# A change to a kernel

A Trainium2 kernel in raw Bass. Each change is traced through the code before it is run; then its result is given, and at the end why.

## The inputs

From the reference program:

~~~python
D_MODEL = 1024
BATCH = 1
SEQ = 512
DEPTH = 1
HEAD_DIM = 64
NSA_HEADS = 8
NSA_KV_GROUPS = 2
SWA_HEADS = 8
SWA_KV_GROUPS = 2
FOX_HEADS = 8
MIX_WIDTH = 8 * HEAD_DIM
N_BRANCH = 3
Q_BLOCK = 128
CMP_LEN = 32
CMP_STRIDE = 16
CMP_HIDDEN = 256
SLC_LEN = 64
SLC_TOPK = 8
NSA_WINDOW = 256
SWA_WINDOW = 128
N_BUCKETS = 32
MAX_DISTANCE = 128
D_FF = 256 * ((8 * D_MODEL // 3 + 255) // 256)
CONV_WIDTH = 3
RMS_EPS = 1e-6
NEG_INF = -1e30
FORCE_SCORE = 1e9
N_QK_GAINS = 6
KV_A = NSA_KV_GROUPS * HEAD_DIM
KV_B = SWA_KV_GROUPS * HEAD_DIM
IN_SPLITS = (
    ('a_q', NSA_HEADS * HEAD_DIM), ('a_kc', KV_A), ('a_vc', KV_A), ('a_ks', KV_A), ('a_vs', KV_A),
    ('a_kw', KV_A), ('a_vw', KV_A), ('a_gate', NSA_HEADS * 3),
    ('b_q', SWA_HEADS * HEAD_DIM), ('b_k', KV_B), ('b_v', KV_B),
    ('c_q', FOX_HEADS * HEAD_DIM), ('c_k', FOX_HEADS * HEAD_DIM), ('c_v', FOX_HEADS * HEAD_DIM),
    ('c_f', FOX_HEADS),
    ('merge', N_BRANCH * D_MODEL),
)
DEPTH_2 = 2
def setup_inputs(seed=0):
    out = dict(first_inputs(seed))
    for name, value in second_inputs(seed + 1).items():
        if name != "x":
            out[name + "_2"] = value
    return out
def setup_inputs(seed=0):
    import zlib
    import numpy as np
    out = dict(_drawn_inputs(seed))
    spreads = {}
    factors = {'qk_gain': 2.922,
     'sinks': 7.727,
     'conv_b': 3.78,
     'b_ada_2': 2.752,
     'q_scale_2': 8.0,
     'k_scale_2': 8.0,
     'sgu_ln_g_2': 25.069,
     'sgu_ln_b_2': 25.059,
     'b_spatial_2': 25.528,
     'w_branch_a_2': 3.224}
    for name, (base, spread) in spreads.items():
        noise = np.random.default_rng([zlib.crc32(name.encode()), seed]).standard_normal(out[name].shape)
        drawn = base * np.exp(spread * noise) if base else spread * noise
        out[name] = jnp.asarray(drawn.astype(out[name].dtype))
    for name, factor in factors.items():
        out[name] = (out[name] * factor).astype(out[name].dtype)
    return out
~~~

## The kernel

This version passes the check below. Parts that the changes do not touch are left out, as marked.

~~~python
from contextlib import ExitStack
import numpy as np
import concourse.bass as bass
from concourse import mybir
F32 = mybir.dt.float32
R32 = mybir.dt.float32r
ACT = mybir.ActivationFunctionType
ALU = mybir.AluOpType
AX = mybir.AxisListType
P = 128
T = 512
TT = T // P
D = 1024
DK = D // P
HD = 64
# ... lines 16 to 20 left out
FH = FT // 2
N_CMP = 31
CMP_HID = 256
L_TAB = 384
LAYERS = 2
# ... lines 26 to 29 left out
SHIFT1, SCALE1, GATE1, SHIFT2, SCALE2, GATE2 = [i * DK for i in range(6)]
# ... lines 31 to 41 left out
    ident = np.eye(P, dtype=np.float32)
    block = ((p // HD) == (c // HD)).astype(np.float32)
    win = np.where(p >= c, np.float32(MASKED), np.float32(0)).astype(np.float32)
    causal = np.zeros((P, T), np.float32)
# ... lines 46 to 75 left out
    before = (np.arange(P)[:, None] < np.arange(P)[None, :]).astype(np.float32)
# ... lines 77 to 83 left out
    side = np.arange(P) // HD
# ... lines 85 to 94 left out
        self.sem, self.n, self.eng = sem, 0, eng
# ... lines 96 to 99 left out
class Program:
    def __init__(self, nc, dram):
        self.nc, self.dram, self.previous, self.stages = nc, dram, None, 0
    def sb(self, ctx, name, shape, dtype=F32):
        return ctx.enter_context(self.nc.sbuf_tensor(f"{name}_{self.stages}", shape, dtype))
    def ps(self, ctx, name, shape):
        return ctx.enter_context(self.nc.psum_tensor(f"{name}_{self.stages}", shape, F32))
    def stage(self, *names, pool_dma=()):
        return Stage(self, names, pool_dma)
# ... lines 109 to 114 left out
        self.prog, self.names, self.pool_dma = prog, names + pool_dma, pool_dma
# ... lines 116 to 120 left out
        self.block = nc.Block()
        block = self.block.__enter__()
        before = self.prog.previous
        if before is not None and before.sems:
            @block.sync
            def _(sp):
                for name, sem in zip(before.names, before.sems):
                    if name not in before.pool_dma:
                        sp.sem_clear(sem)
        if before is not None and before.pool_dma:
            @block.gpsimd
            def _(pool):
                for name, sem in zip(before.names, before.sems):
                    if name in before.pool_dma:
                        pool.dma_reset(range(sem.num, sem.num + 1))
                        pool.sem_clear(sem)
# ... lines 137 to 153 left out
        total = [0] * self.slots
# ... lines 155 to 207 left out
        self.prog, self.cond, self.first, self.end = prog, cond, first, end
# ... lines 209 to 214 left out
        self.summed = ctx.enter_context(prog.nc.semaphore(f"ada_summed_{first}"))
# ... lines 216 to 251 left out
        cols = slice(4 * self.first, 4 * self.end)
        with prog.stage("biased") as (block, s):
            @block.tensor
            def _(pe):
                self.sum_columns(pe, self.all_rows)
# ... lines 257 to 268 left out
            def _(sp):
                for sem in self.loaded + [self.row, self.summed]:
                    sp.sem_clear(sem)
# ... lines 272 to 276 left out
        def _(act):
            for k in range(src.shape[1]):
                act.copy(hi[:, k, :], src[:, k, :]).then_inc(s["hi_ready"], 1)
        @block.vector
        def _(dve):
            for k in range(src.shape[1]):
                dve.wait_ge(s["hi_ready"], k + 1)
                dve.tensor_tensor(lo[:, k, :], src[:, k, :], hi[:, k, :].bitcast(F32), ALU.subtract)
def rows(w, k=DK):
    return w.rearrange("(k p) n -> p k n", p=P)
def vectors(prog, ring, groups, also=()):
# ... lines 288 to 304 left out
            def _(pe):
                pe.wait_ge(s["loaded"], 16 * sum(len(views) for dst, views in groups))
                for i, (dst, views) in enumerate(groups):
                    n = dst.shape[-1]
                    last = pe.transpose(bank[:, i, 0:n], lines[0:n, i, :], prog.ident[0:n, 0:n])
                last.then_inc(s["turned"], 1)
            @block.vector
            def _(dve):
                dve.wait_ge(s["turned"], 1)
                for i, (dst, views) in enumerate(groups):
                    dve.tensor_copy(dst, bank[:, i, 0:dst.shape[-1]])
def as_rows(view):
    return view.rearrange("(k p) -> k p", p=P)
ALL, LEFT, RIGHT = slice(0, P), slice(0, HD), slice(HD, P)
# ... lines 319 to 321 left out
        sq = prog.sb(ctx, "squares", [P, 2, T])
        root = prog.sb(ctx, "root", [P, T])
        rstd = prog.sb(ctx, "rstd", [P, T])
        total = prog.ps(ctx, "total", [P, T])
# ... lines 326 to 336 left out
            def _(pe):
                for k in range(DK):
                    pe.wait_ge(s["squared"], k + 1)
                    pe.matmul(total[:, :], prog.ones[:, :], sq[:, k % 2, :], start=(k == 0),
                              stop=(k == DK - 1)).then_inc(s["summed"], 1)
            @block.vector
            def _(dve):
                dve.wait_ge(s["root_ready"], 1)
                dve.reciprocal(rstd[:, :], root[:, :]).then_inc(s["rstd_ready"], 1)
                dve.wait_ge(s["rstd_ready"], 1)
                for k in range(DK):
                    dve.scalar_tensor_tensor(out=dst[:, k, :], in0=src[:, k, :], scalar=gain[:, k:k + 1],
                                             in1=rstd[:, :], op0=ALU.mult, op1=ALU.mult)
# ... lines 350 to 353 left out
        sq = prog.sb(ctx, "squares", [P, 3, T])
        gather = prog.gather
        root = prog.sb(ctx, "root", [n_rows, T])
        rstd = prog.sb(ctx, "rstd", [n_rows, T])
        total = prog.ps(ctx, "total", [n_rows, T])
# ... lines 359 to 366 left out
                act.wait_ge(s["summed"], len(tiles))
# ... lines 368 to 376 left out
                              stop=(i == len(tiles) - 1)).then_inc(s["summed"], 1)
# ... lines 378 to 394 left out
def transpose_tiles(prog, jobs, pieces=1):
    nc = prog.nc
    with ExitStack() as ctx:
        banks = prog.ps(ctx, "turned", [P, 4, T])
# ... lines 399 to 403 left out
            def _(pe):
                for j, (sources, dst) in enumerate(jobs):
                    if j >= 4:
                        pe.wait_ge(s["emptied_dve"] if j % 2 == 0 else s["emptied_act"], (j - 4) // 2 + 1)
                    for i, src in enumerate(sources):
                        last = pe.transpose(banks[:, j % 4, i * P:(i + 1) * P], src, prog.ident[:, :])
                    last.then_inc(s["turned"], 1)
            @block.vector
            def _(dve):
                for j in range(0, len(jobs), 2):
                    dve.wait_ge(s["turned"], j + 1)
                    dve.tensor_copy(jobs[j][1], bank(j)).then_inc(s["emptied_dve"], 1)
            @block.scalar
            def _(act):
                for j in range(1, len(jobs), 2):
                    act.wait_ge(s["turned"], j + 1)
                    act.copy(jobs[j][1], bank(j)).then_inc(s["emptied_act"], 1)
# ... lines 421 to 424 left out
        banks = prog.ps(ctx, "products", [P, 4, T])
# ... lines 426 to 432 left out
            def _(sp):
                ring.run_ahead(sp, end)
            @block.tensor
            def _(pe):
                for j in range(len(tiles)):
                    bank = banks[:, j % 4, :]
                    if j >= 4:
                        pe.wait_ge(s["emptied_dve"] if j % 2 == 0 else s["emptied_act"], (j - 4) // 2 + 1)
                    split.product(pe, s, 2 * j, bank, h_hi, h_lo, 0, True, False)
                    split.product(pe, s, 2 * j + 1, bank, h_hi, h_lo, 4, False, True)
# ... lines 443 to 474 left out
        turned = prog.ps(ctx, "turned", [P, 2, T])
        summed = prog.ps(ctx, "summed", [P, 2, T])
# ... lines 477 to 579 left out
                        dve.tensor_scalar(probs, probs, a, None, ALU.mult).then_inc(s["scaled"], 1)
                    else:
                        dve.tensor_scalar(probs, probs, a, x["factor"], ALU.mult, ALU.mult).then_inc(s["scaled"], 1)
# ... lines 583 to 595 left out
def unit(q, k, n, v, tile, opens, closes, bias=None, extra=None, sink=None, minus_sink=None, factor=None, first=True,
         last=True):
# ... lines 598 to 619 left out
    for which in range(2):
# ... lines 621 to 633 left out
    for part in range(2):
# ... lines 635 to 663 left out
                def _(sp):
                    for t in range(TT):
                        sp.dma_start(x_tok[:, t, :], d["x"][0, t * P:(t + 1) * P, :]).then_inc(s["loaded"], 16)
                    sp.dma_start(prog.gather[:, :], d["cst_norm"]).then_inc(s["loaded"], 16)
                    sp.wait_ge(s["loaded"], 16 * TT + 16)
                @block.gpsimd
                def _(pool):
                    pool.memset(prog.zeros[:, :], 0.0)
# ... lines 672 to 688 left out
                def _(dve):
                    for g in (0, 2, 4):
                        dve.tensor_scalar(gains[:, g:g + 1], gains[:, g:g + 1], HD ** -0.5, None, ALU.mult)
                    for l in range(LAYERS):
                        q_scale = late[:, 32 + l * SMALL + 4 * DK:32 + l * SMALL + 4 * DK + 1]
                        dve.tensor_scalar(q_scale, q_scale, HD ** -0.5, None, ALU.mult)
                @block.scalar
                def _(act):
                    act.activation(cond, cond, ACT.Silu)
# ... lines 698 to 725 left out
            def _(sp):
                ring.clear(sp)
# ... lines 728 to 822 left out
            def _(act):
                act.activation(w_tok[:, :, P:P + 3 * H], w_tok[:, :, P:P + 3 * H], ACT.Sigmoid)
# ... lines 825 to 828 left out
            def _(act):
                act.copy(near[:, :, P:3 * P], tables[:, :, T - 2 * P:T])
            @block.vector
            def _(dve):
                dve.tensor_tensor(near[:, :, 0:P], tables[:, :, T - 3 * P:T - 2 * P],
                                  prog.window.unsqueeze(1).to_broadcast([P, H, P]), ALU.add)
                for h in range(H):
                    g = w_tok[:, 0, P + 3 * h:P + 3 * h + 1]
                    dve.tensor_scalar(factors[:, h:h + 1], g, prog.seen, None, ALU.mult)
# ... lines 838 to 872 left out
        hid = prog.sb(ctx, "hid", [P, 2, 2, 2 * N_CMP])
        banks = prog.ps(ctx, "hidden", [P, 4, T])
# ... lines 875 to 877 left out
            def _(sp):
                for which in range(2):
                    sp.dma_start(w2[:, which, :, :], rows(d["cmp_w2"][0, which], 2)).then_inc(s["loaded"], 16)
                ring.run_ahead(sp, at["cmp_w1"] + 2)
# ... lines 882 to 923 left out
            def _(act):
                for j in range(4):
                    act.wait_ge(s["hidden_ready"], j + 1)
                    act.activation(hid[:, j // 2, j % 2, :], banks[:, j, 0:2 * N_CMP],
                                   ACT.Gelu_apprx_tanh).then_inc(s["gelu_ready"], 1)
# ... lines 929 to 940 left out
            def _(sp):
                sp.dma_start(sinks[:, 0, :], d["sinks"].to_broadcast([P, H])).then_inc(s["loaded"], 16)
            @block.vector
            def _(dve):
                dve.wait_ge(s["loaded"], 16)
                dve.tensor_scalar(sinks[:, 1, :], sinks[:, 0, :], -1.0, None, ALU.mult)
# ... lines 947 to 992 left out
                def _(sp):
                    sp.dma_start(fb[:, :], d["forget_bias"].rearrange("a h -> h a")).then_inc(s["loaded"], 16)
# ... lines 995 to 1003 left out
                def _(pool):
                    pool.memset(right[:, :, :], 0.0).then_inc(s["ones_ready"], 1)
                    pool.memset(left[:, :], 0.0).then_inc(s["ones_ready"], 1)
# ... lines 1007 to 1037 left out
def merge_branches(prog, ring, c0, h, oT, y, n_branch, ada=None):
# ... lines 1039 to 1042 left out
    with ExitStack() as ctx:
# ... lines 1044 to 1057 left out
        with prog.stage(*Split.SEMS, "o_rounded", "o_split", "gate_ready", "part_ready", "added",
                        "y_rounded") as (block, s):
            @block.sync
            def _(sp):
                ring.run_ahead(sp, c0 + n)
# ... lines 1063 to 1112 left out
            def _(dve):
# ... lines 1114 to 1117 left out
                def weigh(i):
                    b, m = i // DK, i % DK
                    total = whole[m]
# ... lines 1121 to 1153 left out
def residual_product(prog, ring, c0, y, xT, factor=None, ada=None):
    nc = prog.nc
    with ExitStack() as ctx:
        banks = prog.ps(ctx, "banks", [P, 4, T])
# ... lines 1158 to 1162 left out
        with prog.stage(*Split.SEMS, "added") as (block, s):
            @block.sync
            def _(sp):
                ring.run_ahead(sp, c0 + 2)
# ... lines 1167 to 1176 left out
            def _(act):
                for i in range(2 * DK):
                    if ada and i % 2 == 0:
                        ada.load(act, ADA_B + ADA_C * (i // 2 - 1))
                    split.round(act, s, i)
            @block.vector
            def _(dve):
                def add(m):
                    dve.wait_ge(s["piece_used"], 2 * m + 2)
                    scale = 1.0 if factor is None else factor[:, m:m + 1]
                    dve.scalar_tensor_tensor(out=xT[:, m, :], in0=banks[:, m % 4, :], scalar=scale, in1=xT[:, m, :],
                                             op0=ALU.mult, op1=ALU.add).then_inc(s["added"], 1)
# ... lines 1189 to 1196 left out
def conv_ffn(prog, ring, at, part, h, xT, conv_w, conv_b, ada):
# ... lines 1198 to 1202 left out
    with ExitStack() as ctx:
        hid_hi, hid_lo = [prog.sb(ctx, name, [P, FH, T], R32) for name in ("hid_hi", "hid_lo")]
        with ExitStack() as up:
# ... lines 1206 to 1218 left out
            with prog.stage(*Split.SEMS, "tap_ready", "conv_ready", "gelu_ready", "hid_ready", "hid_rounded",
                            "rest_ready", "step") as (block, s):
                @block.sync
                def _(sp):
                    ring.run_ahead(sp, c0 + (FH + 1) // 2)
# ... lines 1224 to 1234 left out
                def _(act):
                    def tap(m):
# ... lines 1237 to 1239 left out
                        act.activation(taps[:, m % 2, :], gate_ps[:, m % 2, :], ACT.Copy,
                                       scale=conv_w[:, 2, f0 + m:f0 + m + 1]).then_inc(s["tap_ready"], 1)
                    def gelu(m):
                        act.wait_ge(s["conv_ready"], m + 1)
                        act.activation(taps[:, m % 2, :], taps[:, m % 2, :], ACT.Gelu_apprx_tanh,
                                       bias=conv_b[:, f0 + m:f0 + m + 1]).then_inc(s["gelu_ready"], 1)
# ... lines 1246 to 1265 left out
                def _(dve):
# ... lines 1267 to 1281 left out
                    def rest_of_hid(m):
                        dve.wait_ge(s["hid_rounded"], m + 1)
                        dve.tensor_tensor(hid_lo[:, m, :], whole[:, m % 2, :], hid_hi[:, m, :].bitcast(F32),
                                          ALU.subtract).then_inc(s["rest_ready"], 1)
# ... lines 1286 to 1312 left out
                def _(sp):
                    ring.run_ahead(sp, c1 + DK // 2)
# ... lines 1315 to 1323 left out
                def _(act):
                    for i in range(n * DK):
                        if i % n == 0:
                            ada.load(act, ada_down + ADA_D * (i // n - 1))
                        split.round(act, s, i)
                @block.vector
                def _(dve):
                    def add(m):
                        dve.wait_ge(s["piece_used"], n * (m + 1))
                        dve.tensor_tensor(xT[:, m, :], banks[:, m % 4, :], xT[:, m, :], ALU.add).then_inc(s["added"], 1)
# ... lines 1334 to 1344 left out
EXPERTS, TOP, GROUPS, TOP_GROUPS = 64, 8, 8, 4
FF = 256
# ... lines 1347 to 1378 left out
class Experts:
    WHOLE, FIRST, SECOND = range(3)
    def __init__(self, prog, ctx, l):
# ... lines 1382 to 1386 left out
        self.shared = [d["ws_gate_2"][l], d["ws_up_2"][l], d["ws_down_2"][l]]
# ... lines 1388 to 1401 left out
                         self.routed[m][self.l, e].rearrange("(p k) n -> p (k n)", p=P)).then_inc(self.up_loaded[slot], 16)
    def load_down(self, sp, slot, e):
        sp.dma_start(self.mem[:, slot, 4 * DK * P:6 * DK * P],
                     self.routed[2][self.l, e].rearrange("(p k) n -> p (k n)", p=P)).then_inc(self.down_loaded[slot], 16)
# ... lines 1406 to 1456 stand in the diff
    n_rows = 2 * MAX_NORMED
    with ExitStack() as ctx:
        whole = prog.sb(ctx, "h_whole", [P, 2, T])
        vT = prog.sb(ctx, "vT_s", [P, T])
        sq = prog.sb(ctx, "squares", [P, 2, T])
        root = prog.sb(ctx, "root", [n_rows, T])
        rstd = prog.sb(ctx, "rstd", [n_rows, T])
        turned_sin = prog.sb(ctx, "rotated", [P, T])
        affine = prog.sb(ctx, "affine", [P, 2, SGU])
        stats = prog.sb(ctx, "stats", [P, TT, 6])
        moments = prog.sb(ctx, "moments", [P, TT, 4])
        banks = prog.ps(ctx, "products", [P, 4, T])
        turned = prog.ps(ctx, "turned", [P, 2, T])
        total = prog.ps(ctx, "total", [P, T])
# ... lines 1471 to 1489 left out
        with prog.stage(*Split.SEMS, "gather_loaded", "rope_loaded", "tables", "affine_loaded", "h_made", "h_rounded", "h_split", "emptied_dve",
                        "emptied_act", "squared", "summed", "root_ready", "rstd_ready", "spread_ready", "normed",
# ... lines 1492 to 1494 left out
            def _(sp):
# ... lines 1496 to 1498 left out
                for i, name in enumerate(("sgu_ln_g_2", "sgu_ln_b_2")):
                    sp.dma_start(affine[:, i, :], d[name][l:l + 1, :].to_broadcast([P, SGU])).then_inc(s["affine_loaded"], 16)
# ... lines 1501 to 1506 left out
            def _(pool):
                pool.memset(prog.zeros[:, :], 0.0)
            @block.tensor
            def _(pe):
                def sum_squares(n):
                    pe.wait_ge(s["squared"], n + 1)
                    first = n_rows - 2 - 2 * n
                    pe.matmul(total[0:n_rows, :], prog.gather[:, first:first + n_rows], sq[:, n % 2, :], start=(n == 0),
                              stop=(n == 4)).then_inc(s["summed"], 1)
                def spread_rstd(n):
                    pe.wait_ge(s["rstd_ready"], 1)
# ... lines 1518 to 1522 left out
                def swap_pairs(n):
                    pe.wait_ge(s["normed"], n + 1)
                    if n == 0:
                        pe.wait_ge(s["rope_loaded"], 16)
                        pe.wait_ge(s["root_ready"], 1)
                    else:
                        pe.wait_ge(s["sin_ready"], n)
                    pe.matmul(total[:, :], swap, heads[n], start=True, stop=True).then_inc(s["swapped"], 1)
# ... lines 1531 to 1569 left out
            def _(act):
# ... lines 1571 to 1579 left out
                def square(n):
                    act.wait_ge(s["emptied_dve"], by_dve[normed_at[n]])
                    if n >= 2:
                        act.wait_ge(s["summed"], n - 1)
                    act.activation(sq[:, n % 2, :], heads[n], ACT.Square).then_inc(s["squared"], 1)
                def gelu_z(t):
                    act.wait_ge(s["z_turned"], t + 1)
                    act.activation(v[:, t, :], turned[:, t % 2, :], ACT.Gelu).then_inc(s["gelu_z"], 1)
# ... lines 1588 to 1592 left out
                for i in range(1, 28):
# ... lines 1594 to 1603 left out
                    if i == 15:
                        act.wait_ge(s["summed"], 5)
                        act.activation(root[:, :], total[0:n_rows, :], ACT.Sqrt, bias=prog.eps[0:n_rows, 0:1],
                                       scale=1.0 / HD).then_inc(s["root_ready"], 1)
# ... lines 1608 to 1613 left out
                act.wait_ge(s["moments_ready"], TT)
                act.activation(moments[:, :, 2], moments[:, :, 1], ACT.Sqrt,
                               bias=prog.ln_eps[:, 0:1]).then_inc(s["z_root"], 1)
                gelu_u(3)
            @block.vector
            def _(dve):
                def make_h(k):
                    if k >= 2:
                        dve.wait_ge(s["h_split"], k - 1)
                    dve.tensor_scalar(whole[:, k % 2, :], xT[:, k, :], mod[:, SCALE1 + k:SCALE1 + k + 1],
                                      mod[:, SHIFT1 + k:SHIFT1 + k + 1], ALU.mult, ALU.add).then_inc(s["h_made"], 1)
                def rest_of_h(k):
                    dve.wait_ge(s["h_rounded"], k + 1)
                    dve.tensor_tensor(h_lo[:, k, :], whole[:, k % 2, :], h_hi[:, k, :].bitcast(F32),
                                      ALU.subtract).then_inc(s["h_split"], 1)
# ... lines 1629 to 1632 left out
                def scale(n):
# ... lines 1634 to 1636 left out
                def rotate(n):
# ... lines 1638 to 1640 left out
                    dve.tensor_tensor(turned_sin[:, :], total[:, :], sin, ALU.mult).then_inc(s["sin_ready"], 1)
# ... lines 1642 to 1646 left out
                def centre(t):
                    dve.wait_ge(s["gelu_z"], t + 1)
                    dve.bn_stats(stats[:, t, :], v[:, t, :]).then_inc(s["stats_ready"], 1)
                    dve.wait_ge(s["stats_ready"], t + 1)
                    dve.bn_aggr(moments[:, t, 0:2], stats[:, t, :]).then_inc(s["moments_ready"], 1)
                    dve.wait_ge(s["moments_ready"], t + 1)
                    dve.scalar_tensor_tensor(out=v[:, t, :], in0=v[:, t, :], scalar=moments[:, t, 0:1],
                                             in1=affine[:, 0, :], op0=ALU.subtract,
                                             op1=ALU.mult).then_inc(s["centred"], 1)
# ... lines 1656 to 1706 left out
def spatial_gating(prog, l, v, oT):
    nc, d = prog.nc, prog.dram
    with ExitStack() as ctx:
# ... lines 1710 to 1715 left out
        turned = prog.ps(ctx, "turned_w", [P, 2, T])
        wide = prog.ps(ctx, "wide", [P, 4, P])
        banks = prog.ps(ctx, "mixed", [P, 2, T])
        with prog.stage("loaded", "turned", "w_ready", "wide_ready", "b_ready", "mixed_ready", "step") as (block, s):
            @block.sync
            def _(sp):
                sp.dma_start(w_s[:, :, :], d["w_spatial_2"][l].rearrange("g i j -> i g j")).then_inc(s["loaded"], 16)
                sp.dma_start(b_s[:, :], d["b_spatial_2"][l]).then_inc(s["loaded"], 16)
                sp.dma_start(pairs[:, :], d["cst_pairs"]).then_inc(s["loaded"], 16)
# ... lines 1725 to 1746 left out
            def _(act):
                for j in range(2):
                    act.wait_ge(s["turned"], j + 1)
                    act.copy(w_sT[:, 4 * j:4 * j + 4, :].rearrange("p g i -> p (g i)"), turned[:, j, :]).then_inc(s["w_ready"], 1)
# ... lines 1751 to 1762 left out
def route_tokens(prog, experts, late_norms, mod, xT, rw, rb, shared_down, shared_down_loaded,
                 hid, sel, seat, info, plan, base):
    nc, d = prog.nc, prog.dram
    gain, shift = late_norms[:, 0, :], late_norms[:, 1, :]
# ... lines 1767 to 1771 left out
        rows_hat = prog.sb(ctx, "rows_hat", [P, TT, D])
        stats = prog.sb(ctx, "stats", [P, TT, 2, 6])
        moments = prog.sb(ctx, "moments", [P, TT, 2])
        root = prog.sb(ctx, "root", [P, TT])
        rstd = prog.sb(ctx, "rstd", [P, TT, 2])
# ... lines 1777 to 1787 left out
        to = prog.sb(ctx, "units_to", [P, 2, EXPERTS])
# ... lines 1789 to 1793 left out
        cols = prog.sb(ctx, "cols", [P, 20])
# ... lines 1795 to 1797 left out
        before, index = prog.before, prog.index
        banks = prog.ps(ctx, "banks", [P, 8, T])
# ... lines 1800 to 1820 left out
                def forward(t):
                    for m in range(DK):
                        last = pe.transpose(banks[:, 2 * t + m // 4, (m % 4) * P:(m % 4 + 1) * P],
                                            xT[:, m, t * P:(t + 1) * P], prog.ident[:, :])
                    last.then_inc(s["rows_turned"], 1)
# ... lines 1826 to 1911 left out
                def row_stats(t):
                    dve.wait_ge(s["rows_turned"], t + 1)
                    for side in range(2):
                        dve.bn_stats(stats[:, t, side, :], banks[:, 2 * t + side, :]).then_inc(s["stats_ready"], 1)
                    dve.wait_ge(s["stats_ready"], 2 * t + 2)
                    dve.bn_aggr(moments[:, t, :], stats[:, t, :, :].rearrange("p a n -> p (a n)")).then_inc(s["moments_ready"], 1)
# ... lines 1918 to 2065 left out
def routed_experts(prog, experts, seat, info, plan, base):
    nc, d = prog.nc, prog.dram
    with ExitStack() as ctx:
# ... lines 2069 to 2075 left out
        xT = prog.sb(ctx, "x_turned", [P, 2, DK, P])
        gated = prog.sb(ctx, "gated", [P, 2, FF])
        hid = prog.sb(ctx, "hid_seats", [P, 2, FF])
# ... lines 2079 to 2086 left out
        with prog.stage("matched", "found", "noted", "read_noted", "turned", "copied_dve", "copied_act",
# ... lines 2088 to 2172 left out
            def _(pe):
# ... lines 2174 to 2220 left out
                def down(r, b):
# ... lines 2222 to 2225 left out
                    for side in range(2):
                        if past(j, 1):
                            pe.wait_ge(s["y_dve"] if side == 0 else s["y_act"], j)
# ... lines 2229 to 2264 left out
            def _(act):
                def copy(r, b):
                    j = 2 * r + b
                    act.wait_ge(s["turned"], j + 1)
# ... lines 2269 to 2283 left out
                def weigh(r, b):
# ... lines 2285 to 2289 left out
                    act.activation(y[:, b, 512:1024], y_ps[:, 1, :], ACT.Copy,
                                   scale=share[:, bass.ds(j, 1)]).then_inc(s["y_act"], 1)
# ... lines 2292 to 2314 left out
            def _(dve):
                def match(r, b):
# ... lines 2317 to 2323 left out
                    for t in range(TT):
                        for i, e in enumerate(es):
                            part = ALL if b == 0 else halves[i]
# ... lines 2327 to 2343 left out
                def copy(r, b):
                    j = 2 * r + b
                    dve.wait_ge(s["turned"], j + 1)
# ... lines 2347 to 2397 left out
                    weigh(r, 0)
                    copy(r + 1, 0)
                    match(r + 2, 1)
                both(1)
# ... lines 2402 to 2435 stand in the diff
                    dve.wait_ge(s[f"loaded_{j}"], 16)
                    dve.tensor_tensor(rows_sb[:, j, 0:2, :], rows_sb[:, j, 0:2, :], rows_sb[:, j, 2:4, :],
                                      ALU.add).then_inc(s["halved"], 1)
# ... lines 2439 to 2451 stand in the diff
        rb = prog.sb(ctx, "router_bias", [P, LAYERS, EXPERTS])
        lists = prog.sb(ctx, "lists", [P, sum(LISTS)])
        prog.before, prog.count, prog.index, prog.limits, prog.steps, prog.behind, prog.absent, prog.turns = [
            lists[:, sum(LISTS[0:i]):sum(LISTS[0:i + 1])] for i in range(len(LISTS))]
        tables = [(lists[:, :], d["cst_lists"])]
        for l in range(LAYERS):
            tables += [(router[:, l, :, :], d["router_w_2"][l].rearrange("(k p) n -> p k n", p=P)),
                       (rb[:, l, :], d["router_bias_2"][l:l + 1, :].to_broadcast([P, EXPERTS]))]
        for l in range(LAYERS):
            mod = all_mod[:, 6 * DK * l:6 * DK * (l + 1)]
            small = late[:, 32 + l * SMALL:32 + (l + 1) * SMALL]
            norms = small[:, 0:4 * DK].rearrange("p (i k) -> p i k", i=4)
            qk = small[:, 4 * DK:4 * DK + 2]
            with ExitStack() as mixer:
# ... lines 2466 to 2469 left out
                with ExitStack() as heads:
# ... lines 2471 to 2477 left out
                    token_inputs(prog, ring, at, l, xT, mod, h, qk, tables if l == 0 else [], qT, kT, v_tok,
# ... lines 2479 to 2483 left out
                residual_product(prog, ring, at["w_out"], y, xT, mod[:, GATE1:GATE1 + DK])
                with prog.stage("none") as (block, s):
                    @block.sync
                    def _(sp):
                        ring.clear(sp)
            with ExitStack() as summed, ExitStack() as moe:
                shared_down = prog.sb(summed, "shared_down", [P, 2, D])
                hid = prog.sb(summed, "hid_shared", [P, 2, T])
                shared_loaded = summed.enter_context(nc.semaphore("shared_down_loaded"))
# ... lines 2493 to 2498 left out
                route_tokens(prog, experts, norms, mod, xT, router[:, l, :, :], rb[:, l, :], shared_down, shared_loaded,
                             hid, sel, seat, info, plan, base)
                routed_experts(prog, experts, seat, info, plan, base)
                with prog.stage("none") as (block, s):
                    @block.sync
# ... lines 2504 to 2527 stand in the diff
    dram["tokens"] = nc.dram_tensor("tokens", [T, D], F32, kind="Internal").ap()
    dram["results"] = nc.dram_tensor("results", [T * TOP, D], F32, kind="Internal").ap()
    with ExitStack() as ctx:
        square = prog.sb(ctx, "square", [P, CST_W])
        prog.ones = prog.sb(ctx, "ones", [P, P])
        prog.eps = prog.sb(ctx, "eps", [P, 1])
        prog.ln_eps = prog.sb(ctx, "ln_eps", [P, 1])
        prog.ident = square[:, IDENT:IDENT + P]
        prog.block_ones = square[:, BLOCK:BLOCK + P]
        prog.window = square[:, WIN:WIN + P]
        prog.causal = square[:, CAUSAL:CAUSAL + T]
        prog.seen = square[:, SEEN:SEEN + 1]
        prog.fox = square[:, FOXSEL:FOXSEL + H]
        xT = prog.sb(ctx, "xT", [P, DK, T])
        with prog.stage("loaded") as (block, s):
            @block.sync
            def _(sp):
                sp.dma_start(square[:, :], dram["cst_square"]).then_inc(s["loaded"], 16)
                sp.wait_ge(s["loaded"], 16)
            @block.gpsimd
            def _(pool):
                pool.memset(prog.ones[:, :], 1.0)
                pool.memset(prog.eps[:, :], RMS_EPS)
                pool.memset(prog.ln_eps[:, :], LN_EPS)
# ... lines 2552 to 2559 stand in the diff
          "w_in_2", "q_scale_2", "k_scale_2", "sgu_ln_g_2", "sgu_ln_b_2", "w_spatial_2", "b_spatial_2",
          "w_branch_a_2", "w_branch_b_2", "w_out_2", "ln1_g_2", "ln1_b_2", "router_w_2", "router_bias_2", "w_gate_2",
          "w_up_2", "w_down_2", "ws_gate_2", "ws_up_2", "ws_down_2", "ln2_g_2", "ln2_b_2"]
def kernel(**inputs):
# ... lines 2564 to 2568 left out
    given.update(shape_constants())
# ... lines 2570 to 2572 left out
    out = nc.dram_tensor("out_0_dram", (1, T, D), F32, kind="ExternalOutput").ap()
    build(nc, dram, out)
    return run_bass_kernel_spmd(nc, [arrays], core_ids=[0]).results[0]["out_0_dram"]
~~~

## The check

Each version is built for the chip and then run in the instruction-level simulator with its race detector on. The run must end, and the outputs must be finite and agree with the reference within bounds. A version can fail by a data race, a semaphore race, a deadlock, NaN or inf, wrong values, a read of memory that it has not written, or a refusal by the build. The simulator fills memory that was never written with NaN and refuses most reads of bytes that still belong to an earlier tile.

## Change 1, to the kernel above

~~~diff
--- before.py
+++ after.py
@@ -1406,51 +1406,6 @@
     def clear(self, sp):
         for sem in self.up_loaded + self.down_loaded:
             sp.sem_clear(sem)
-def layer_norm(prog, xT, gain, shift):
-    nc = prog.nc
-    with ExitStack() as ctx:
-        sq = prog.sb(ctx, "squares", [P, 2, T])
-        mean = prog.sb(ctx, "mean", [P, T])
-        root = prog.sb(ctx, "root", [P, T])
-        rstd = prog.sb(ctx, "rstd", [P, T])
-        total = prog.ps(ctx, "total", [P, 2, T])
-        with prog.stage("total_ready", "mean_ready", "centred", "squared", "summed", "root_ready",
-                        "rstd_ready", "scaled") as (block, s):
-            @block.tensor
-            def _(pe):
-                for k in range(DK):
-                    last = pe.matmul(total[:, 0, :], prog.ones[:, :], xT[:, k, :], start=(k == 0), stop=(k == DK - 1))
-                last.then_inc(s["total_ready"], 1)
-                for k in range(DK):
-                    pe.wait_ge(s["squared"], k + 1)
-                    pe.matmul(total[:, 1, :], prog.ones[:, :], sq[:, k % 2, :], start=(k == 0),
-                              stop=(k == DK - 1)).then_inc(s["summed"], 1)
-            @block.scalar
-            def _(act):
-                for k in range(DK):
-                    act.wait_ge(s["centred"], k + 1)
-                    if k >= 2:
-                        act.wait_ge(s["summed"], k - 1)
-                    act.activation(sq[:, k % 2, :], xT[:, k, :], ACT.Square).then_inc(s["squared"], 1)
-                act.wait_ge(s["summed"], DK)
-                act.activation(root[:, :], total[:, 1, :], ACT.Sqrt, bias=prog.ln_eps[:, 0:1],
-                               scale=1.0 / D).then_inc(s["root_ready"], 1)
-                for k in range(DK):
-                    act.wait_ge(s["scaled"], k + 1)
-                    act.activation(xT[:, k, :], xT[:, k, :], ACT.Identity, bias=shift[:, k:k + 1])
-            @block.vector
-            def _(dve):
-                dve.wait_ge(s["total_ready"], 1)
-                dve.tensor_scalar(mean[:, :], total[:, 0, :], 1.0 / D, None, ALU.mult).then_inc(s["mean_ready"], 1)
-                dve.wait_ge(s["mean_ready"], 1)
-                for k in range(DK):
-                    dve.tensor_tensor(xT[:, k, :], xT[:, k, :], mean[:, :], ALU.subtract).then_inc(s["centred"], 1)
-                dve.wait_ge(s["root_ready"], 1)
-                dve.reciprocal(rstd[:, :], root[:, :]).then_inc(s["rstd_ready"], 1)
-                dve.wait_ge(s["rstd_ready"], 1)
-                for k in range(DK):
-                    dve.scalar_tensor_tensor(out=xT[:, k, :], in0=xT[:, k, :], scalar=gain[:, k:k + 1],
-                                             in1=rstd[:, :], op0=ALU.mult, op1=ALU.mult).then_inc(s["scaled"], 1)
 def token_inputs(prog, ring, at, l, xT, mod, h, qk, tables, qT, kT, v_tok, zT, uT, v):
     nc, d = prog.nc, prog.dram
     h_hi, h_lo = h
@@ -2402,34 +2357,133 @@
                 with dve.Fori(2, end + 1) as r:
                     both(r)
                 weigh(end, 1)
-def combine(prog, shared_down, hid, shared_loaded, xT, factor):
+def combine(prog, shared_down, hid, shared_loaded, xT, factor, gain, shift, rows_of_norm, out):
     nc, d = prog.nc, prog.dram
     results = d["results"].rearrange("(t p r) n -> t p r n", p=P, r=TOP)
     half_r = TOP // 2
     with ExitStack() as ctx:
         rows_sb = prog.sb(ctx, "rows_sb", [P, 2 * TT, half_r, D])
-        banks = prog.ps(ctx, "turned_sum", [P, DK, T])
-        with prog.stage(*[f"loaded_{j}" for j in range(2 * TT)], "halved", "paired", "turned") as (block, s):
+        rows_hat = prog.sb(ctx, "rows_hat", [P, 2, D])
+        stats = prog.sb(ctx, "stats", [P, TT, 2, 6])
+        moments = prog.sb(ctx, "moments", [P, TT, 2])
+        root = prog.sb(ctx, "root", [P, TT])
+        rstd = prog.sb(ctx, "rstd", [P, TT, 2])
+        if out is not None:
+            norm_rows = prog.sb(ctx, "norm_rows", [P, 2, D])
+            done_rows = prog.sb(ctx, "done_rows", [P, TT, D])
+        banks = prog.ps(ctx, "banks", [P, 8, T])
+        with prog.stage(*[f"loaded_{j}" for j in range(2 * TT)], "halved", "paired", "turned", "updated", "rows_made",
+                        "stats_ready", "moments_ready", "root_ready", "rstd_ready", "offset_ready", "normalised",
+                        "backed", "applied", "norm_loaded", "scaled", "finished", "last_scaled",
+                        "last_finished", "stored") as (block, s):
+            nought = prog.causal[0:1, :]
+            def sums(t, m):
+                return banks[:, 2 * (t % 2) + m // 4, (m % 4) * P:(m % 4 + 1) * P]
+            def tile(t):
+                return slice(t * P, (t + 1) * P)
             @block.sync
             def _(sp):
                 for j in range(2 * TT):
                     t, part = j // 2, j % 2
                     sp.dma_start(rows_sb[:, j, :, :],
                                  results[t, :, part * half_r:(part + 1) * half_r, :]).then_inc(s[f"loaded_{j}"], 16)
+                    if out is not None and j == 1:
+                        for i in range(2):
+                            sp.dma_start(norm_rows[:, i, :], rows_of_norm[i].to_broadcast([P, D])).then_inc(
+                                s["norm_loaded"], 16)
+                if out is not None:
+                    for t in range(TT):
+                        if t < TT - 1:
+                            sp.wait_ge(s["finished"], t + 1)
+                        else:
+                            sp.wait_ge(s["last_finished"], 1)
+                        sp.dma_start(out[0, tile(t), :], done_rows[:, t, :]).then_inc(s["stored"], 16)
+                    sp.wait_ge(s["stored"], 16 * TT)
             @block.tensor
             def _(pe):
-                pe.wait_ge(shared_loaded, 16)
-                for m in range(DK):
-                    for k in range(2):
-                        pe.matmul(banks[:, m, :], shared_down[:, k, m * P:(m + 1) * P], hid[:, k, :], start=(k == 0),
-                                  stop=False)
-                for j in range(2 * TT):
-                    t, part = j // 2, j % 2
-                    cols = slice(t * P, (t + 1) * P)
+                def shared(t):
+                    if t >= 2:
+                        pe.wait_ge(s["updated"], DK * (t - 1))
+                    for side in range(2):
+                        pe.matmul(banks[:, 2 * (t % 2) + side, :], nought[:, 0:P], nought, start=True, stop=False)
+                    for m in range(DK):
+                        for k in range(2):
+                            pe.matmul(sums(t, m), shared_down[:, k, m * P:(m + 1) * P], hid[:, k, tile(t)],
+                                      start=False, stop=False)
+                def add(t, part):
+                    j = 2 * t + part
                     pe.wait_ge(s["paired"], j + 1)
                     for m in range(DK):
-                        pe.matmul(banks[:, m, cols], rows_sb[:, j, 0, m * P:(m + 1) * P], prog.ident[:, :],
-                                  start=False, stop=(j == 2 * TT - 1)).then_inc(s["turned"], 1)
+                        pe.matmul(sums(t, m), rows_sb[:, j, 0, m * P:(m + 1) * P], prog.ident[:, :], start=False,
+                                  stop=(part == 1 and m % 4 == 3)).then_inc(s["turned"], 1)
+                def forward(t):
+                    if t >= 1:
+                        pe.wait_ge(s["normalised"], 2 * t)
+                    for m in range(DK):
+                        pe.wait_ge(s["updated"], DK * t + m + 1)
+                        last = pe.transpose(banks[:, 4 + m // 4, (m % 4) * P:(m % 4 + 1) * P], xT[:, m, tile(t)],
+                                            prog.ident[:, :])
+                        if m % 4 == 3:
+                            last.then_inc(s["rows_made"], 1)
+                def back(t):
+                    if out is not None:
+                        return
+                    for m in range(DK):
+                        if m % 4 == 0:
+                            pe.wait_ge(s["normalised"], 2 * t + m // 4 + 1)
+                            if t >= 1:
+                                pe.wait_ge(s["applied"], DK * t)
+                        last = pe.transpose(banks[:, 6 + m // 4, (m % 4) * P:(m % 4 + 1) * P],
+                                            rows_hat[:, t % 2, m * P:(m + 1) * P], prog.ident[:, :])
+                        if m % 4 == 3:
+                            last.then_inc(s["backed"], 1)
+                pe.wait_ge(shared_loaded, 16)
+                shared(0)
+                shared(1)
+                add(0, 0)
+                add(0, 1)
+                for t in range(1, TT):
+                    add(t, 0)
+                    forward(t - 1)
+                    add(t, 1)
+                    back(t - 1)
+                    if t + 1 < TT:
+                        shared(t + 1)
+                forward(TT - 1)
+                back(TT - 1)
+            @block.scalar
+            def _(act):
+                for t in range(TT):
+                    act.wait_ge(s["moments_ready"], t + 1)
+                    act.activation(root[:, t:t + 1], moments[:, t, 1:2], ACT.Sqrt,
+                                   bias=prog.ln_eps[:, 0:1]).then_inc(s["root_ready"], 1)
+                    act.wait_ge(s["offset_ready"], t + 1)
+                    if out is not None and t >= 2:
+                        act.wait_ge(s["finished"], t - 1)
+                    for side in range(2):
+                        act.activation(rows_hat[:, t % 2, side * 512:(side + 1) * 512], banks[:, 4 + side, :],
+                                       ACT.Identity, bias=rstd[:, t, 1:2],
+                                       scale=rstd[:, t, 0:1]).then_inc(s["normalised"], 1)
+                    if out is None:
+                        for m in range(DK if t < TT - 1 else 4):
+                            if m % 4 == 0:
+                                act.wait_ge(s["backed"], 2 * t + m // 4 + 1)
+                            act.activation(xT[:, m, tile(t)], banks[:, 6 + m // 4, (m % 4) * P:(m % 4 + 1) * P],
+                                           ACT.Identity, bias=shift[:, m:m + 1],
+                                           scale=gain[:, m:m + 1]).then_inc(s["applied"], 1)
+            def finish_rows(eng, t, scaled, finished, n):
+                eng.wait_ge(s["normalised"], 2 * t + 2)
+                eng.tensor_tensor(done_rows[:, t, :], rows_hat[:, t % 2, :], norm_rows[:, 0, :],
+                                  ALU.mult).then_inc(s[scaled], 1)
+                eng.wait_ge(s[scaled], n)
+                eng.tensor_tensor(done_rows[:, t, :], done_rows[:, t, :], norm_rows[:, 1, :],
+                                  ALU.add).then_inc(s[finished], 1)
+            if out is not None:
+                @block.gpsimd
+                def _(pool):
+                    pool.wait_ge(s["norm_loaded"], 32)
+                    for t in range(TT - 1):
+                        finish_rows(pool, t, "scaled", "finished", t + 1)
             @block.vector
             def _(dve):
                 def pair(j):
@@ -2439,13 +2493,46 @@
                     dve.wait_ge(s["halved"], j + 1)
                     dve.tensor_tensor(rows_sb[:, j, 0, :], rows_sb[:, j, 0, :], rows_sb[:, j, 1, :],
                                       ALU.add).then_inc(s["paired"], 1)
-                for j in range(2 * TT):
-                    pair(j)
-                for m in range(DK):
-                    dve.wait_ge(s["turned"], DK * (2 * TT - 1) + m + 1)
-                    dve.scalar_tensor_tensor(out=xT[:, m, :], in0=banks[:, m, :], scalar=factor[:, m:m + 1],
-                                             in1=xT[:, m, :], op0=ALU.mult, op1=ALU.add)
-def second_block(prog, xT, all_mod, late):
+                def update(t):
+                    for m in range(DK):
+                        if m % 4 == 0:
+                            dve.wait_ge(s["turned"], DK * (2 * t + 1) + m + 4)
+                        dve.scalar_tensor_tensor(out=xT[:, m, tile(t)], in0=sums(t, m), scalar=factor[:, m:m + 1],
+                                                 in1=xT[:, m, tile(t)], op0=ALU.mult, op1=ALU.add).then_inc(s["updated"], 1)
+                def row_stats(t):
+                    for side in range(2):
+                        dve.wait_ge(s["rows_made"], 2 * t + side + 1)
+                        dve.bn_stats(stats[:, t, side, :], banks[:, 4 + side, :]).then_inc(s["stats_ready"], 1)
+                    dve.wait_ge(s["stats_ready"], 2 * t + 2)
+                    dve.bn_aggr(moments[:, t, :],
+                                stats[:, t, :, :].rearrange("p a n -> p (a n)")).then_inc(s["moments_ready"], 1)
+                def row_scale(t):
+                    dve.wait_ge(s["moments_ready"], t + 1)
+                    dve.wait_ge(s["root_ready"], t + 1)
+                    dve.reciprocal(rstd[:, t, 0:1], root[:, t:t + 1]).then_inc(s["rstd_ready"], 1)
+                    dve.wait_ge(s["rstd_ready"], t + 1)
+                    dve.scalar_tensor_tensor(out=rstd[:, t, 1:2], in0=moments[:, t, 0:1], scalar=-1.0,
+                                             in1=rstd[:, t, 0:1], op0=ALU.mult, op1=ALU.mult).then_inc(s["offset_ready"], 1)
+                pair(0)
+                pair(1)
+                for t in range(1, TT):
+                    pair(2 * t)
+                    update(t - 1)
+                    pair(2 * t + 1)
+                    row_stats(t - 1)
+                    row_scale(t - 1)
+                update(TT - 1)
+                row_stats(TT - 1)
+                row_scale(TT - 1)
+                if out is not None:
+                    dve.wait_ge(s["norm_loaded"], 32)
+                    finish_rows(dve, TT - 1, "last_scaled", "last_finished", 1)
+                else:
+                    dve.wait_ge(s["backed"], 2 * TT)
+                    for m in range(4, DK):
+                        dve.tensor_scalar(xT[:, m, tile(TT - 1)], banks[:, 7, (m % 4) * P:(m % 4 + 1) * P],
+                                          gain[:, m:m + 1], shift[:, m:m + 1], ALU.mult, ALU.add)
+def second_block(prog, xT, all_mod, late, out):
     nc, d = prog.nc, prog.dram
     with ExitStack() as ctx:
         router = prog.sb(ctx, "router", [P, LAYERS, DK, EXPERTS])
@@ -2504,24 +2591,13 @@
                     def _(sp):
                         experts.clear(sp)
                 moe.close()
-                combine(prog, shared_down, hid, shared_loaded, xT, mod[:, GATE2:GATE2 + DK])
+                combine(prog, shared_down, hid, shared_loaded, xT, mod[:, GATE2:GATE2 + DK], norms[:, 2, :],
+                        norms[:, 3, :], [d["ln2_g_2"][l:l + 1, :], d["ln2_b_2"][l:l + 1, :]],
+                        out if l == LAYERS - 1 else None)
                 with prog.stage("none") as (block, s):
                     @block.sync
                     def _(sp):
                         sp.sem_clear(shared_loaded)
-            layer_norm(prog, xT, norms[:, 2, :], norms[:, 3, :])
-def store(prog, xT, out):
-    nc = prog.nc
-    with ExitStack() as ctx:
-        x_tok = prog.sb(ctx, "x_tok", [P, TT, D])
-        transpose_tiles(prog, [([xT[:, m, t * P:(t + 1) * P] for m in range(4 * j, 4 * j + 4)],
-                                x_tok[:, t, j * 512:(j + 1) * 512]) for t in range(TT) for j in range(2)])
-        with prog.stage("stored") as (block, s):
-            @block.sync
-            def _(sp):
-                for t in range(TT):
-                    sp.dma_start(out[0, t * P:(t + 1) * P, :], x_tok[:, t, :]).then_inc(s["stored"], 16)
-                sp.wait_ge(s["stored"], 16 * TT)
 def build(nc, dram, out):
     prog = Program(nc, dram)
     dram["scratch"] = nc.dram_tensor("scratch", [H, P * L_TAB], F32, kind="Internal").ap()
@@ -2552,8 +2628,7 @@
         mod = prog.sb(ctx, "all_mod", [P, 6 * DK * LAYERS])
         late = prog.sb(ctx, "late", [P, 32 + LAYERS * SMALL])
         first_block(prog, xT, mod, late)
-        second_block(prog, xT, mod, late)
-        store(prog, xT, out)
+        second_block(prog, xT, mod, late, out)
         prog.finish()
 INPUTS = ["x", "rel_bias", "norm_mix", "norm_ffn", "w_in", "forget_bias", "qk_gain", "cmp_pos", "cmp_w1", "cmp_w2",
           "sinks", "w_branch", "w_out", "w_gate", "w_up", "conv_w", "conv_b", "w_down", "c_2", "w_ada_2", "b_ada_2",
~~~

### Trace

1. Hunks in order.
 - `layer_norm` removed, with its own stage and PSUM.
 - `combine` takes `gain`, `shift`, `rows_of_norm`, `out`; adds `rows_hat`, `stats`, `moments`, `root`, `rstd`, and for the last layer `norm_rows`, `done_rows`. PSUM becomes `banks` [P,8,T]: 0-3 sums, 4-5 forward, 6-7 back. The stage gains about 17 semaphores.
 - sync adds norm loads and output stores. PE becomes `shared/add/forward/back`. ACT gets root, normalise and apply. Pool runs `finish_rows` for t=0..2. DVE gets `update`, `row_stats`, `row_scale` and a tail.
 - `second_block` passes `out` for l=1; `layer_norm` and `store` calls go.

2. PSUM space: the old `turned_sum` was [P,DK,T], 8 banks; the new tensor is 8 banks too. Same footprint.

3. SBUF in the last layer, bytes per partition: rows_sb 8*4*1024*4=131072; rows_hat 8192; norm_rows 8192; done_rows 16384; small ones 272; together 164112. Alive around it: xT 16384, ones and eps 520, mod 384, router 4096, rb 512, shared_down 8192, hid 4096, square about 3.6 KiB by its named parts, late about 400. That is near 202300 against about 208 KiB. `lists` and other long-lived tensors have sizes left out; about 10 KiB remain for them. `moe.close()` precedes, so expert memory is gone. An exact total cannot be formed.

4. Zeroing matmul: `banks[:, 2*(t%2)+side, :], nought[:, 0:P], nought, start=True`. K=1, M=128, N=512, one bank. Is the product zero? `causal` begins as `np.zeros((P, T))`; its fill is left out. `win` masks p>=c and is added to tables columns T-3P:T-2P, so p is a query and the tables are right-aligned; a causal mask of that form sits in the last P columns, leaving the stationary row's columns 0..127 zero, and zero times a finite mask is zero. With keys on p, row 0 is unmasked anyway. The printed lines do not show a nonzero in both operands.

5. Accumulation: the start clears the bits of the whole bank and sets them on all 512 columns. Later `start=False` matmuls to 128-column slices add. The Trainium skill's PSUM page warns that a second first-matmul flag in one bank wipes the first group's bits; only one per bank is issued here, ahead of the rest. `stop` falls only on m=3 and m=7 of part 1; per that page the stop flag has no effect on the chip. A simulator view per bank also closes at m%4==3.

6. Sums against update. `update(t)` waits `turned` >= 8(2t+1)+m+4. t=0, m=0: 12, meaning add(0,1) m=3 is done, bank 0 complete; m=4: 16, bank 1 complete. t=3: 60 and 64; 8*8=64 in total. The bank is next rewritten by shared(t+2), after `updated` >= DK*(t+1): shared(2) waits 8, shared(3) waits 16. DVE reads of banks 0-1 are over by then.

7. Forward banks 4-5. forward(t) waits `updated` >= 8t+m+1 per slice and `normalised` >= 2t. `row_stats` reads bank 4 at `rows_made` 2t+1, while PE may write bank 5: different banks. ACT reads 4-5 only after `moments_ready` t+1, after both bn_stats. forward(1) waits `normalised` 2, which covers the DVE reads through the moments chain.

8. Scalars: `rstd[:,t,0:1]` is waited on by `rstd_ready` before the second op on DVE; mean is covered by `moments_ready`. Offset = -mean*rstd. ACT waits `offset_ready` t+1, later than both. Value: x*rstd - mean*rstd, matching the old centring. The variance is taken over two 512 chunks by bn_aggr.

9. Back banks 6-7 in layer 0. back(t) waits `normalised` 2t+1, then 2t+2; `applied` >= 8t. ACT gives 8 per tile for t=0..2, 24 in total; back(3) waits 24. ACT at t=3 takes only m=0..3 (bank 6, `backed` 7); DVE waits `backed` 8 and reads bank 7 only. PE writes bank 7 while ACT reads 6; disjoint banks.

10. rows_hat slot reuse. Layer 0: ACT writes slot 0 for t=2 after its own wait `backed` >= 2 in t=0's apply, so back(0) has read it. Layer 1: `finished` >= t-1: t=2 waits 1, t=3 waits 2; Pool's first op of tiles 0 and 1 is done. Tile 3 is in slot 1, read by DVE after `normalised` 8. Nothing rewrites it.

11. xT ordering: ACT's apply to tile t follows `backed`, which follows PE's forward reads of that tile and, through `updated`, DVE's write. DVE's update of tile t+1 touches other columns. The DVE tail on m=4..7 of tile 3 follows `backed` 8, and ACT writes m=0..3 there. Disjoint.

12. Deadlock walk. PE: shared 0, shared 1, add(0,0), add(0,1), add(1,0), which needs `paired` 3. DVE: pair 0,1,2, update(0), pair 3, row_stats(0). PE forward(0) takes `updated` 1..8, then add(1,1) takes `paired` 4, back(0) needs ACT, which needs DVE's row_scale, which needs `root_ready` 1. No cycle. Middle trip t=2: pair 4, update(1) needs add(1,1), issued before back(0); add(2,1) needs `paired` 6, placed after update(1) on DVE. Last: forward(3) needs `normalised` 6 and `updated` 32. All are reachable.

13. Last-layer output. Two norm DMAs share `norm_loaded`; the waits are for the full 32, so neither can be confused. Pool works only on SBUF, legal, and waits `scaled` t+1 between its dependent ops. DVE uses separate `last_scaled` and `last_finished`, so two engines never mix counts. SP stores t=0..2 on `finished` 1..3 and t=3 on `last_finished`, then waits 64. SP's loads are all issued before these waits.

14. Removed waits: `layer_norm` and `store` were separate stages; xT is complete before the combine stage ends, and the following "none" stage clears `shared_loaded` after PE's wait. `transpose_tiles` stays defined. Semaphores: 27 in the stage, and a few held outside. Norm gains `norms[:, 2, :]` are the same operands as formerly used, and the rows `ln2_g_2`, `ln2_b_2` are inputs.

15. Weighing: no printed line leaves an access unordered. The riskiest new accesses are the banks 0-3 reuse, closed by `pe.wait_ge(s["updated"], DK * (t - 1))`, and the zero row, whose fill is not printed. SBUF space has a modest unknown. The forecast is that the version passes.

Verdict before the run: it passes the check (chance of passing: 85 in 100).

### Result

The version passed the check. It also gave the right result on a Trainium2 chip.

## Why change 1 passed

A near version failed with a semaphore race:

~~~text
SemaphoreRace: Pool (I-24975) waits for semaphore $108 stored_61 >= 16, which can be met by SP (I-24714) (incremented it to 16) and also by SP (I-24716) (incremented it to 32): on hardware the wait may pass after either.
~~~

From that version to this one:

~~~diff
--- before.py
+++ after.py
@@ -2371,9 +2371,10 @@
         if out is not None:
             norm_rows = prog.sb(ctx, "norm_rows", [P, 2, D])
-            done_rows = prog.sb(ctx, "done_rows", [P, 2, D])
+            done_rows = prog.sb(ctx, "done_rows", [P, TT, D])
         banks = prog.ps(ctx, "banks", [P, 8, T])
         with prog.stage(*[f"loaded_{j}" for j in range(2 * TT)], "halved", "paired", "turned", "updated", "rows_made",
                         "stats_ready", "moments_ready", "root_ready", "rstd_ready", "offset_ready", "normalised",
-                        "backed", "applied", "norm_loaded", "scaled", "finished", "stored") as (block, s):
+                        "backed", "applied", "norm_loaded", "scaled", "finished", "last_scaled",
+                        "last_finished", "stored") as (block, s):
             nought = prog.causal[0:1, :]
             def sums(t, m):
@@ -2393,6 +2394,9 @@
                 if out is not None:
                     for t in range(TT):
-                        sp.wait_ge(s["finished"], t + 1)
-                        sp.dma_start(out[0, tile(t), :], done_rows[:, t % 2, :]).then_inc(s["stored"], 16)
+                        if t < TT - 1:
+                            sp.wait_ge(s["finished"], t + 1)
+                        else:
+                            sp.wait_ge(s["last_finished"], 1)
+                        sp.dma_start(out[0, tile(t), :], done_rows[:, t, :]).then_inc(s["stored"], 16)
                     sp.wait_ge(s["stored"], 16 * TT)
             @block.tensor
@@ -2468,13 +2472,11 @@
                                            ACT.Identity, bias=shift[:, m:m + 1],
                                            scale=gain[:, m:m + 1]).then_inc(s["applied"], 1)
-            def finish_rows(eng, t):
+            def finish_rows(eng, t, scaled, finished, n):
                 eng.wait_ge(s["normalised"], 2 * t + 2)
-                if t >= 2:
-                    eng.wait_ge(s["stored"], 16 * (t - 1))
-                eng.tensor_tensor(done_rows[:, t % 2, :], rows_hat[:, t % 2, :], norm_rows[:, 0, :],
-                                  ALU.mult).then_inc(s["scaled"], 1)
-                eng.wait_ge(s["scaled"], t + 1)
-                eng.tensor_tensor(done_rows[:, t % 2, :], done_rows[:, t % 2, :], norm_rows[:, 1, :],
-                                  ALU.add).then_inc(s["finished"], 1)
+                eng.tensor_tensor(done_rows[:, t, :], rows_hat[:, t % 2, :], norm_rows[:, 0, :],
+                                  ALU.mult).then_inc(s[scaled], 1)
+                eng.wait_ge(s[scaled], n)
+                eng.tensor_tensor(done_rows[:, t, :], done_rows[:, t, :], norm_rows[:, 1, :],
+                                  ALU.add).then_inc(s[finished], 1)
             if out is not None:
                 @block.gpsimd
@@ -2482,5 +2484,5 @@
                     pool.wait_ge(s["norm_loaded"], 32)
                     for t in range(TT - 1):
-                        finish_rows(pool, t)
+                        finish_rows(pool, t, "scaled", "finished", t + 1)
             @block.vector
             def _(dve):
@@ -2524,5 +2526,6 @@
                 row_scale(TT - 1)
                 if out is not None:
-                    finish_rows(dve, TT - 1)
+                    dve.wait_ge(s["norm_loaded"], 32)
+                    finish_rows(dve, TT - 1, "last_scaled", "last_finished", 1)
                 else:
                     dve.wait_ge(s["backed"], 2 * TT)
~~~

The easiest place to break was the reuse of `done_rows` while its output DMAs are in flight. All four stores add 16 to one semaphore, `stored`. The near version had `done_rows` as `[P, 2, D]` and made the engine wait `eng.wait_ge(s["stored"], 16 * (t - 1))` before refilling a slot. For t=2 that is 16. The message says this wait by Pool can be met by SP I-24714 (to 16) or I-24716 (to 32). These are likely the stores of tiles 0 and 1, so the wait does not prove that tile 0's rows were read.

Here `done_rows = prog.sb(ctx, "done_rows", [P, TT, D])` gives each tile its own slot and the intermediate wait is gone. The only wait left on `stored` is `sp.wait_ge(s["stored"], 16 * TT)`, 64, the full total of four stores.

The rule, in the message and on the Trainium skill's DMA page: with two DMAs in flight on one semaphore, a partial count does not say which has finished.

The diff also separates `last_scaled` and `last_finished` from Pool's counters. In the near version DVE raised `scaled` and `finished` too, without an order against Pool's work on tile 2; the message names no pair there, and that part alone is not run.

The trace in hindsight. The forecast was right. Step 13 decided it: only the full 32 and 64 are awaited, and Pool and DVE keep separate counters. It never says that `done_rows` has four slots, so no store must finish before a refill; step 10 traces reuse only for `rows_hat`.

Step 1 is false in "gains about 17 semaphores": the stage went from 11 to 27, a gain of 16, and step 14's 27 is right. The bank waits (8 and 16), the `turned` waits (12, 16, 60, 64) and the 164112 bytes recount correctly.

Step 4 guessed at the left-out fill of `causal`, and step 3 left the size of `lists` open. The pass settles that the memory fits and that the opening product does no visible harm to the values.

To carry over. When output DMAs share one completion semaphore and a change reuses their source slots, check every wait below the full total: while a later DMA may be in flight together with one that the wait counts, it cannot show which DMA has finished. A slot per tile with one wait for the full total needs no such wait.
